# A change to a kernel

A Trainium2 kernel in Tile for eight cores. Each change is traced through the code before it is run; then its result is given, and at the end why.

## The inputs

From the reference program:

~~~python
D_MODEL = 1024
BATCH = 1
SEQ = 1024
DEPTH = 1
CTX_LEN = 256
GRID_W = 64
HEAD_DIM = 64
GQA_HEADS = 8
GQA_KV_HEADS = 2
GQA_GROUP = GQA_HEADS // GQA_KV_HEADS
DIFF_HEADS = 4
DIFF_V_DIM = 2 * HEAD_DIM
MIX_WIDTH = GQA_HEADS * HEAD_DIM + DIFF_HEADS * DIFF_V_DIM
A_Q_COLS = GQA_HEADS * HEAD_DIM
A_KV_COLS = GQA_KV_HEADS * HEAD_DIM
B_QK_COLS = DIFF_HEADS * 2 * HEAD_DIM
B_V_COLS = DIFF_HEADS * DIFF_V_DIM
QKV_COLS = A_Q_COLS + 2 * A_KV_COLS + 2 * B_QK_COLS + B_V_COLS
Q_BLOCK = 128
ROPE_THETA = 10000.0
N_EXPERTS = 32
TOP_K = 4
D_FF = D_MODEL
SWIGLU_ALPHA = 1.702
SWIGLU_LIMIT = 7.0
EXPERT_BLOCK = 128
N_MOD = 6
EPS = 1e-6
kernel_name = 'hybrid_gqa_diffattn_moe_dit_layer'
_drawn_inputs = setup_float32
def setup_float32(seed: int = 0) -> dict:
    key = jax.random.key(0)
    ks = jax.random.split(key, 21)
    f32 = jnp.float32
    nrm = lambda k, shape, s: jax.random.normal(k, shape, f32) * s
    return {
        'x': nrm(ks[0], (BATCH, SEQ, D_MODEL), 1.0),
        'c': nrm(ks[1], (BATCH, D_MODEL), 1.0),
        'ctx': nrm(ks[2], (BATCH, CTX_LEN, D_MODEL), 1.0),
        'c_ctx': nrm(ks[3], (D_MODEL,), 1.0),
        'w_ada': nrm(ks[4], (DEPTH, D_MODEL, N_MOD * D_MODEL), 0.5 * D_MODEL ** -0.5),
        'b_ada': nrm(ks[5], (DEPTH, N_MOD * D_MODEL), 0.02),
        'g_attn': 1.0 + nrm(ks[6], (DEPTH, D_MODEL), 0.05),
        'w_qkv': nrm(ks[7], (DEPTH, D_MODEL, QKV_COLS), D_MODEL ** -0.5),
        'gqa_q_norm': 1.0 + nrm(ks[8], (DEPTH, HEAD_DIM), 0.05),
        'gqa_k_norm': 1.0 + nrm(ks[9], (DEPTH, HEAD_DIM), 0.05),
        'diff_lambda': nrm(ks[10], (DEPTH, 4, HEAD_DIM), 0.1),
        'diff_subln': 1.0 + nrm(ks[11], (DEPTH, DIFF_V_DIM), 0.05),
        'w_o': nrm(ks[12], (DEPTH, MIX_WIDTH, D_MODEL), MIX_WIDTH ** -0.5),
        'g_ffn': 1.0 + nrm(ks[13], (DEPTH, D_MODEL), 0.05),
        'w_router': nrm(ks[14], (DEPTH, D_MODEL, N_EXPERTS), D_MODEL ** -0.5),
        'b_router': nrm(ks[15], (DEPTH, N_EXPERTS), 0.01),
        'w_in': nrm(ks[16], (DEPTH, N_EXPERTS, D_MODEL, 2 * D_FF), D_MODEL ** -0.5),
        'b_in': nrm(ks[17], (DEPTH, N_EXPERTS, 2 * D_FF), 0.02),
        'w_out': nrm(ks[18], (DEPTH, N_EXPERTS, D_FF, D_MODEL), D_FF ** -0.5),
        'b_out': nrm(ks[19], (DEPTH, N_EXPERTS, D_MODEL), 0.02),
        'g_final': 1.0 + nrm(ks[20], (D_MODEL,), 0.05),
    }
def setup_float32(seed=0):
    import zlib
    import numpy as np
    out = dict(_drawn_inputs(seed))
    spreads = {}
    factors = {'g_attn': 5.981,
     'gqa_q_norm': 8.0,
     'gqa_k_norm': 8.0,
     'diff_lambda': 3.655,
     'diff_subln': 3.831,
     'b_router': 21.079,
     'b_in': 23.407,
     'b_out': 29.661,
     'g_ffn': 3.292}
    for name, (base, spread) in spreads.items():
        noise = np.random.default_rng([zlib.crc32(name.encode()), seed]).standard_normal(out[name].shape)
        drawn = base * np.exp(spread * noise) if base else spread * noise
        out[name] = __import__('jax').numpy.asarray(drawn.astype(out[name].dtype))
    for name, factor in factors.items():
        out[name] = (out[name] * factor).astype(out[name].dtype)
    return out
def setup_inputs():
    return {k: jnp.asarray(v).astype(jnp.bfloat16) for k, v in setup_float32(0).items()}
~~~

## The kernel

This version passes the check below. Parts that the changes do not touch are left out, as marked.

~~~python
import math
import numpy as np
import concourse.bass as bass
from concourse import mybir
F32 = mybir.dt.float32
BF = mybir.dt.bfloat16
FR = mybir.dt.float32r
F16 = mybir.dt.float16
U32 = mybir.dt.uint32
ALU = mybir.AluOpType
AF = mybir.ActivationFunctionType
AX = mybir.AxisListType
GROUPS = [list(range(8))]
EPS = 1e-6
CAP = 192
BLKS = [(0, 128), (128, 64)]
def input_shard_spec():
    ex = ("core_a", "core_b", "hbm")
    return {
        "w_in": (None, ex, None, None),
        "b_in": (None, ex, None),
        "w_out": (None, ex, None, None),
        "b_out": (None, ex, None),
    }
def _tables():
    rows = 1024 // 64
    row = np.repeat(np.arange(rows, dtype=np.float32), 64)
    col = np.tile(np.arange(64, dtype=np.float32), rows)
    inv = 10000.0 ** (-np.arange(16, dtype=np.float32) / 16)
    ang = np.stack([row[:, None] * inv, col[:, None] * inv], axis=1).astype(np.float32)
    cos, sin = np.cos(ang), np.sin(ang)
    c = np.stack([cos, cos], axis=2).reshape(1024, 64)
    s = np.stack([-sin, sin], axis=2).reshape(1024, 64)
    f = lambda a: a.reshape(8, 128, 64).transpose(1, 0, 2).reshape(128, 512)
    return np.concatenate([f(c), f(s)], axis=1).astype(np.float32)
def _consts():
    p = np.arange(128, dtype=np.float32)[:, None]
    return np.concatenate(
        [
            np.eye(128, dtype=np.float32),
            np.tile(np.arange(1, CAP + 1, dtype=np.float32)[None, :], (128, 1)),
            p + 1,
# ... lines 43 to 48 stand in the diff
def kernel(tc, ins, outs):
    nc = tc.nc
    V, A, P, T, S = nc.vector, nc.scalar, nc.gpsimd, nc.tensor, nc.sync
    out = outs[0]
    x_in, ctx_in = ins["x"][0], ins["ctx"][0]
    w_ada, b_ada, w_qkv = ins["w_ada"][0], ins["b_ada"][0], ins["w_qkv"][0]
    w_in, w_out = ins["w_in"][0], ins["w_out"][0]
# ... lines 56 to 66 stand in the diff
        def at(name, shape, dt, off):
            return ar.tile(shape, dt, name=name, tag=name, offset=off)
# ... lines 69 to 111 stand in the diff
            A.dma_start(
                out=x_sb[:, 2 + 2 * i : 4 + 2 * i, :],
                in_=x_in[256 * i : 256 * i + 256, :].rearrange("(t p) d -> p t d", p=128),
            )
        S.dma_start(out=gq[:, 0, :], in_=ins["gqa_q_norm"][0].partition_broadcast(128))
        S.dma_start(out=gq[:, 1, :], in_=ins["gqa_k_norm"][0].partition_broadcast(128))
        tabs = at("tabs", [128, 2, 8, 64], F32, 139776)
        S.dma_start(out=tabs[:], in_=tab[:, :].rearrange("p (a t f) -> p a t f", a=2, t=8))
        S.dma_start(out=wa2[:], in_=w_ada[:, bass.ds(pid * 512 + 2048, 512)].rearrange("(k p) c -> p k c", p=128))
        cst = sm.tile([128, NCST - 128], F32, name="cst")
        S.dma_start(out=cst[:], in_=cst_d[:, 128:NCST])
        dl = sm.tile([128, 4, 64], BF, name="dl")
        S.dma_start(out=dl[:], in_=ins["diff_lambda"][0].partition_broadcast(128))
        subg = sm.tile([128, 128], BF, name="subg")
        S.dma_start(out=subg[:], in_=ins["diff_subln"][0].partition_broadcast(128))
        brt = sm.tile([128, 32], BF, name="brt")
        S.dma_start(out=brt[:], in_=ins["b_router"][0].partition_broadcast(128))
        wrt = sm.tile([128, 8, 32], BF, name="wrt")
        S.dma_start(out=wrt[:], in_=ins["w_router"][0].rearrange("(k p) c -> p k c", p=128))
        idf = idf[:]
        iota1 = cst[:, 0:CAP]
# ... lines 133 to 142 stand in the diff
        P.memset(half[:], -0.5)
        zt = sm.tile([128, 1024], BF, name="zt")
        P.memset(zt[:], 0.0)
# ... lines 146 to 162 stand in the diff
        mods = sm.tile([128, 8, 5], F32, name="mods")
        m2r = sm.tile([4, 128], F32, name="m2r")
# ... lines 165 to 181 stand in the diff
                sc4[:, :, 2:4].rearrange("p k v -> p v k"), sf[:], sc4[:, :, 0:2].rearrange("p k v -> p v k"), ALU.subtract
            )
            mp = pp.tile([128, 2, 4], F32, name="mp", tag="mm")
# ... lines 185 to 197 stand in the diff
                    mods[:], mx[:], remote_sem=cc.sems[0], repeat="R p i -> S p R i"
                )
                cc.wait_inc(cc.sems[0], inc, acquire=[mods[:]])
            for t in range(10):
                if t < 2:
                    A.activation(scr[:], x_sb[:, t, :], AF.Square, accum_out=ss[:, t : t + 1])
                tp = pp.tile([128, 8, 128], BF, name="tp", tag="tp")
                for k in range(8):
                    T.transpose(tp[:, k, :], x_sb[:, t, k * 128 : k * 128 + 128], idb[:])
# ... lines 207 to 237 stand in the diff
                        bp[:, 0 : 448 - c0],
                        shh[:, v, k : k + 1].to_broadcast([128, 128]),
                        wq[:, k, c0:448],
                        start=k == 0,
                        stop=k == 7,
                    )
                A.copy(bt[:], bp[:, 0 : 448 - c0])
            mp2 = pp.tile([128, 4, 2], F32, name="mp2", tag="mm")
            for i in range(4):
                for k in range(8):
                    T.matmul(mp2[:, i, :], wa2[:, k, i * 128 : i * 128 + 128], sc4[:, k, 0:4:2], start=k == 0, stop=k == 7)
            m2s = sm.tile([128, 4, 2], F32, name="m2s")
# ... lines 250 to 256 stand in the diff
            with tc.collective(replica_groups=GROUPS, shared_outs=[modrow_d[:, :]], sems=1) as cc:
                inc = cc.remote_dma_broadcast_einops(
                    modrow_d[:, :], m2r[:], remote_sem=cc.sems[0], repeat="R i p -> S (R i) p"
# ... lines 260 to 269 stand in the diff
                        T.matmul(
                            ps[:, 0 : 448 - c0], xT[:, k, t * 128 : t * 128 + 128], w[:, k, :], start=k == 0, stop=k == 7
                        )
                    V.scalar_tensor_tensor(
                        rows[:, t, c0:448],
                        ps[:, 0 : 448 - c0],
                        rs[:, t : t + 1],
                        (bc if t < 2 else bx)[:],
# ... lines 278 to 327 stand in the diff
        x1 = at("x1", [128, 1024], F32, 61440)
        gff = at("gff", [128, 1024], BF, 65536)
        gfi = at("gfi", [128, 1024], BF, 67584)
        S.dma_start(out=wo[:], in_=ins["w_o"][0].rearrange("(k p) c -> p k c", p=128))
        S.dma_start(
            out=rowb[:].rearrange("p a b -> p (a b)"),
            in_=modrow_d[:, :].flatten().partition_broadcast(128),
        )
        S.dma_start(out=gff[:], in_=ins["g_ffn"][0].partition_broadcast(128))
        S.dma_start(out=gfi[:], in_=ins["g_final"][:].partition_broadcast(128))
        S.dma_start(out=boutb[:], in_=b_out.partition_broadcast(128))
        S.dma_start(
            out=y_d[:, :].rearrange("(a p) d -> p a d", p=128), in_=zt[:].unsqueeze(1).to_broadcast([128, 10, 1024])
        )
        chunks = []
        def wchunk(e, kind, h):
            i = len(chunks)
            ct = at(f"wc{i}", [128, 8, 512] if kind < 2 else [128, 4, 1024], BF, 69632 + 8192 * (i % 10))
# ... lines 346 to 363 left out
        mxp = sm.tile([128, 2, 8, 2], F32, name="mxp")
        mxb = sm.tile([128, 16 + 128], BF, name="mxb")
        P.memset(mxb[:], 0.0)
        with tc.psum_pool(name="ps2", bufs=2, reuse_waits="tile") as pp, tc.psum_pool(
            name="ps2b", bufs=3, reuse_waits="tile"
        ) as pst, tc.psum_pool(name="ps2c", bufs=1, reuse_waits="tile") as ppv:
            def maxpass(c, h):
                for i in (4 * h, 4 * h + 2):
                    for q in (i, i + 1):
                        sp = pp.tile([128, 1024], F32, name="sp", tag="sp")
                        for n in range(2):
                            T.matmul(
                                sp[:, n * 512 : n * 512 + 512],
                                qT[c][:, q * 128 : q * 128 + 128],
                                kT[c][:, n * 512 : n * 512 + 512],
# ... lines 379 to 381 left out
                        V.tensor_reduce(mxp[:, c, q, 0:1], sp[:], axis=AX.X, op=ALU.max)
                    sp = pp.tile([128, 1024], F32, name="sp", tag="sp")
                    for n in range(2):
                        T.matmul(
                            sp[:, n * 512 : n * 512 + 256],
                            qT[c][:, (i + n) * 128 : (i + n) * 128 + 128],
                            kT[c][:, 1024:1280],
                            start=True,
                            stop=True,
                        )
                    V.tensor_reduce(
                        mxp[:, c, i : i + 2, 1],
                        sp[:].rearrange("p (n f) -> p n f", n=2)[:, :, 0:256],
                        axis=AX.X,
# ... lines 396 to 406 stand in the diff
                npt[0] += 1
                for kt in range(10):
                    st = pst.tile([128, 512], F32, name="st", tag="st")
                    T.matmul(
                        st[:], kT[c][:, kt * 128 : kt * 128 + 128], qT[c][:, h * 512 : h * 512 + 512], start=True, stop=True
                    )
                    A.activation(pt[:, kt, :], st[:], AF.Exp, scale=0.125)
                v, dv, o0 = ((va, 64, 0), (vb, 128, 64))[c]
                for i in range(4):
                    po = ppv.tile([128, 129], F32, name="po", tag="po")
                    for kt in range(10):
                        T.matmul(
                            po[:, 0 : dv + 1], pt[:, kt, i * 128 : i * 128 + 128], v[:, kt, :], start=kt == 0, stop=kt == 9
                        )
# ... lines 421 to 427 stand in the diff
                    maxpass(*order[n + 1])
                expv(*ch)
        with tc.collective(replica_groups=GROUPS, shared_outs=[recv[:]], sems=1) as cc:
            inc = cc.remote_dma_broadcast_einops(recv[:], send[:], remote_sem=cc.sems[0], rearrange="R p S f -> S p R f")
            cc.wait_inc(cc.sems[0], inc, acquire=[recv[:]])
        lp = sm.tile([128, 2, 64], F32, name="lp")
        V.tensor_tensor(lp[:], dl[:, 0:4:2, :], dl[:, 1:4:2, :], ALU.mult)
        ls = sm.tile([128, 2], F32, name="ls")
        V.tensor_reduce(ls[:], lp[:], axis=AX.X, op=ALU.add)
# ... lines 437 to 450 stand in the diff
            sqd = at("sqd", [128, 4, 128], F32, 0)
            V.tensor_tensor(sqd[:], dd[:], dd[:], ALU.mult)
            s4 = sm.tile([128, 4], F32, name="s4")
            V.tensor_reduce(s4[:], sqd[:], axis=AX.X, op=ALU.add)
            r4 = sm.tile([128, 4], F32, name="r4")
            rsqrt(r4[:], s4[:], 4, 1.0 / 128)
            V.tensor_scalar(r4[:], r4[:], 1.0 - (0.8 - 0.6 * math.exp(0.0)), None, op0=ALU.mult)
            P.tensor_copy(mix[:, 0:512].rearrange("p (r f) -> p r f", r=8), recv[:, :, 0:64])
            for hh in range(4):
# ... lines 460 to 478 stand in the diff
            A.activation(sqx[:], x1[:], AF.Square, accum_out=s1[:])
            r1 = sm.tile([128, 1], F32, name="r1")
            rsqrt(r1[:], s1[:], 1, 1.0 / 1024)
# ... lines 482 to 501 stand in the diff
            lgs = sm.tile([128, 32], F32, name="lgs")
            V.tensor_tensor(lgs[:], lg[:], brt[:], ALU.add)
            m8 = sm.tile([128, 8], F32, name="m8")
            V.max(m8[:], lgs[:])
            ngm = sm.tile([128, 1], F32, name="ngm")
            V.tensor_scalar(ngm[:], m8[:, 0:1], -1.0, None, op0=ALU.mult)
            ex = sm.tile([128, 32], F32, name="ex")
            A.activation(ex[:], lgs[:], AF.Exp, bias=ngm[:])
            gsum = sm.tile([128, 1], F32, name="gsum")
# ... lines 511 to 542 stand in the diff
        with tc.psum_pool(name="ps5", bufs=2, reuse_waits="tile") as pp, tc.psum_pool(
            name="ps5b", bufs=3, reuse_waits="tile"
        ) as pf:
            nslot = [0]
            def ew(name, shape, dt, off):
                nslot[0] += 1
                return at(f"{name}_{nslot[0]}", shape, dt, off)
            def dispatch(e):
                b = e % 2
                base = 154272 if b else 0
                sh = ew("S", [128, 8, CAP], F16, base)
                V.tensor_tensor(
                    sh[:],
                    iota1.unsqueeze(1).to_broadcast([128, 8, CAP]),
                    ptok[:, :, e : e + 1].to_broadcast([128, 8, CAP]),
# ... lines 558 to 560 left out
                for bi, (b0, bn) in enumerate(BLKS):
                    mpp = pp.tile([128, 3], F32, name="mpp", tag="mpp")
                    for j in range(8):
                        T.matmul(mpp[0:bn, :], sh[:, j, b0 : b0 + bn], meta[:, j, e, :], start=j == 0, stop=j == 7)
# ... lines 565 to 583 left out
                    V.scalar_tensor_tensor(
                        isx[0:bn], idf_[0:bn, 0:1], -1.0, idf_[0:bn, 1:2], op0=ALU.add, op1=ALU.add
# ... lines 586 to 588 left out
            def ffn(e, wt, disp):
                base, r = disp
                xgT = ew("xgT", [128, 8, CAP], BF, base + 7168)
                for kk in range(2):
                    tpx = pp.tile([128, 4, CAP], BF, name="tpx", tag="tpx")
                    for k in range(4):
                        for bi, (b0, bn) in enumerate(BLKS):
                            kx = kk * 4 + k
                            T.transpose(tpx[:, k, b0 : b0 + bn], r[bi][2][0:bn, kx * 128 : kx * 128 + 128], idb[0:bn, 0:bn])
                    (A.copy if kk else V.tensor_copy)(xgT[:, kk * 4 : kk * 4 + 4, :], tpx[:])
                act = ew("act", [128, 8, CAP], BF, base + 10240)
                for f in range(8):
                    h, fo = f // 4, (f % 4) * 128
                    hp = pf.tile([128, 2, CAP], F32, name="hp", tag="hp")
                    for gl in range(2):
                        for k in range(8):
                            T.matmul(
                                hp[:, gl, :], wt[gl, h][:, k, fo : fo + 128], xgT[:, k, :], start=k == 0, stop=k == 7
# ... lines 607 to 613 stand in the diff
                    th = wk.tile([128, CAP], F32, name="th")
                    A.activation(th[:], xgl[:], AF.Tanh, scale=0.851)
                    tt = wk.tile([128, CAP], F32, name="tt")
                    V.scalar_tensor_tensor(tt[:], th[:], 1.0, xgl[:], op0=ALU.add, op1=ALU.mult)
                    V.scalar_tensor_tensor(act[:, f, :], xl[:], -6.0, tt[:], op0=ALU.max, op1=ALU.mult)
                for bi, (b0, bn) in enumerate(BLKS):
                    ms, isx, _ = r[bi]
                    ys = ew("ys", [128, 1024], F32, 20480 + 4096 * bi)
                    yb = ew("yb", [128, 1024], BF, 28672 + 2048 * bi)
                    for n in range(2):
                        sl = slice(n * 512, n * 512 + 512)
                        yp = pp.tile([128, 512], F32, name="yp", tag="mpp")
                        for f in range(8):
                            T.matmul(
                                yp[0:bn, :], act[:, f, b0 : b0 + bn], wt[2, f // 4][:, f % 4, sl], start=f == 0, stop=f == 7
                            )
                        V.scalar_tensor_tensor(
                            ys[0:bn, sl], yp[0:bn, :], 0.5, boutb[0:bn, e, sl], op0=ALU.mult, op1=ALU.add
                        )
                        A.mul(yb[0:bn, sl], ys[0:bn, sl], ms[0:bn, 2:3])
                    P.indirect_dma_start(
                        out=y_d[:, :],
                        out_offset=bass.IndirectOffsetOnAxis(ap=isx[0:bn, 0:1], axis=0),
                        in_=yb[0:bn, :],
                        in_offset=None,
                        compute_op=ALU.add,
                    )
# ... lines 641 to 647 stand in the diff
            )
            disp = dispatch(0)
            for e in range(4):
                nxt = dispatch(e + 1) if e < 3 else None
# ... lines 652 to 655 left out
        with tc.psum_pool(name="ps6", bufs=2, reuse_waits="tile") as pp:
            yrs = [at(f"yr{n}", [128, 8, 512], BF, 20480 + 8192 * n) for n in range(2)]
            with tc.collective(replica_groups=GROUPS, shared_outs=[y[:] for y in yrs], sems=2) as cc:
                incs = [
                    cc.remote_dma_broadcast_einops(
                        yrs[n][:],
                        y_d[0:1024, n * 512 : n * 512 + 512],
                        remote_sem=cc.sems[n],
                        rearrange="R (S p) f -> S p R f",
                        sizes=dict(p=128),
# ... lines 666 to 668 left out
                for n in range(2):
                    cc.wait_inc(cc.sems[n], incs[n], acquire=[yrs[n][:]])
            for n in range(2):
                sl = slice(n * 512, n * 512 + 512)
# ... lines 673 to 684 left out
            for n in range(2):
                sl = slice(n * 512, n * 512 + 512)
                V.scalar_tensor_tensor(obs[n][:], x1[:, sl], r9[:], gfi[:, sl], op0=ALU.mult, op1=ALU.mult)
        with tc.collective(replica_groups=GROUPS, shared_outs=[y[:] for y in fins], sems=2) as cc:
            incs = [
                cc.remote_dma_broadcast_einops(fins[n][:], obs[n][:], remote_sem=cc.sems[n], repeat="R p f -> S p R f")
                for n in range(2)
            ]
            for n in range(2):
                cc.wait_inc(cc.sems[n], incs[n], acquire=[fins[n][:]])
        for n in range(2):
            sl = slice(n * 512, n * 512 + 512)
            (S, A)[n].dma_start(out=out[0].rearrange("(r p) d -> p r d", p=128)[:, :, sl], in_=fins[n][:])
~~~

## The check

Each version is built for the chip and then run in the instruction-level simulator with its race detector on. The run must end, and the outputs must be finite and agree with the reference within bounds. A version can fail by a data race, a semaphore race, a deadlock, NaN or inf, wrong values, a read of memory that it has not written, or a refusal by the build. The simulator fills memory that was never written with NaN and refuses most reads of bytes that still belong to an earlier tile. Tile gives a tile its slot at its first write; tiles of one tag take their slots in the order in which the code first writes them, while other ready work may be reordered; a deadlock over slots is found when the kernel is built.

## Change 1, to the kernel above

~~~diff
--- before.py
+++ after.py
@@ -43,6 +43,7 @@
             1025 + p,
             1025 + 128 + p,
             np.tile(np.arange(8, dtype=np.float32)[None, :], (128, 1)),
+            np.triu(np.ones((128, 128), dtype=np.float32)),
         ],
         axis=1,
     ).astype(np.float32)
@@ -56,11 +57,10 @@
     b_in, b_out = ins["b_in"][0], ins["b_out"][0]
     tab = nc.inline_tensor(_tables(), name="rope_tab")
     cst_d = nc.inline_tensor(_consts(), name="const_tab")
-    NCST = 128 + CAP + 3 + 8
+    NCST = 128 + CAP + 3 + 8 + 128
     modrow_d = nc.dram_tensor("modrow", [32, 128], F32)
     h2_d = nc.dram_tensor("h2all", [1024, 1024], BF)
     y_d = nc.dram_tensor("ypart", [1280, 1024], BF)
-    fin_d = nc.dram_tensor("finall", [1024, 1024], BF)
     with tc.sbuf_pool(name="arena", bufs=1) as ar, tc.sbuf_pool(name="sm", bufs=1) as sm, tc.sbuf_pool(
         name="wk", bufs=2
     ) as wk:
@@ -69,43 +69,47 @@
         x_sb = at("x_sb", [128, 10, 1024], BF, 0)
         xT = at("xT", [128, 8, 1280], FR, 20480)
         wx = at("wx", [128, 8, 448], FR, 61440)
-        wcx = at("wcx", [128, 8, 320], FR, 75776)
-        wq = at("wq", [128, 8, 448], BF, 86016)
-        rows = at("rows", [128, 10, 448], F32, 93184)
-        TC = at("TC", [128, 8, 4, 64], F32, 111104)
-        TS = at("TS", [128, 8, 4, 64], F32, 119296)
+        wcx = at("wcx", [128, 8, 384], FR, 75776)
+        wq = at("wq", [128, 8, 448], BF, 88064)
+        rows = at("rows", [128, 10, 448], F32, 95232)
+        TC = at("TC", [128, 8, 2, 64], F32, 113152)
+        TS = at("TS", [128, 8, 2, 64], F32, 117248)
         wa1 = at("wa1", [128, 8, 256], BF, 127488)
         wa2 = at("wa2", [128, 8, 512], BF, 131584)
-        qk = at("qk", [128, 10, 4, 65], FR, 143872)
+        qk = at("qk", [128, 10, 4, 64], FR, 143872)
         qT = [at(f"qT{c}", [128, 1024], FR, 154272 + 4096 * c) for c in range(2)]
         kT = [at(f"kT{c}", [128, 1280], FR, 162464 + 5120 * c) for c in range(2)]
-        vec = sm.tile([128, 128], BF, name="vec")
+        vec = sm.tile([16, 128], BF, name="vec")
+        vec2 = sm.tile([128, 128], BF, name="vec2")
         gq = sm.tile([128, 2, 64], BF, name="gq")
         pid = S.partition_id()
+        warm = sm.tile([128, 1], F32, name="warm")
+        V.memset(warm[:], 0.0)
+        A.activation(warm[:], warm[:], AF.Exp)
         S.dma_start(out=vec[0:8, :], in_=ins["c"][0].rearrange("(a b) -> a b", b=128))
         A.dma_start(out=vec[8:16, :], in_=ins["c_ctx"][:].rearrange("(a b) -> a b", b=128))
         idf = sm.tile([128, 128], F32, name="idf")
         A.dma_start(out=idf[:], in_=cst_d[:, 0:128])
         wa1v = w_ada[:, bass.ds(pid * 256, 256)].rearrange("(k p) c -> p k c", p=128)
         S.dma_start(out=wa1[:, 0:4], in_=wa1v[:, 0:4])
+        xo = sm.tile([128, 1024], BF, name="xo")
+        A.dma_start(out=vec2[0:8, :], in_=ins["g_attn"][0].rearrange("(a b) -> a b", b=128))
         S.dma_start(out=wa1[:, 4:8], in_=wa1v[:, 4:8])
-        xo = sm.tile([128, 1024], BF, name="xo")
-        A.dma_start(out=vec[16:24, :], in_=ins["g_attn"][0].rearrange("(a b) -> a b", b=128))
-        A.dma_start(out=vec[30:94, :], in_=b_in.rearrange("e (a b) -> (e a) b", b=128))
-        S.dma_start(out=vec[24:26, :], in_=b_ada[bass.ds(pid * 256, 256)].rearrange("(a b) -> a b", b=128))
-        S.dma_start(out=vec[26:30, :], in_=b_ada[bass.ds(pid * 512 + 2048, 512)].rearrange("(a b) -> a b", b=128))
+        S.dma_start(out=vec2[8:10, :], in_=b_ada[bass.ds(pid * 256, 256)].rearrange("(a b) -> a b", b=128))
+        S.dma_start(out=vec2[10:14, :], in_=b_ada[bass.ds(pid * 512 + 2048, 512)].rearrange("(a b) -> a b", b=128))
+        A.dma_start(out=vec2[14:78, :], in_=b_in.rearrange("e (a b) -> (e a) b", b=128))
         S.dma_start(out=xo[:], in_=x_in[bass.ds(pid * 128, 128), :])
         A.dma_start(out=x_sb[:, 0:2, :], in_=ctx_in.rearrange("(t p) d -> p t d", p=128))
         wqv = w_qkv.rearrange("(k p) c -> p k c", p=128)
         kv = pid // 4
         dh = pid // 2
         for lo, w, src in (
-            (128, 64, kv * 64 + 512),
+            (64, 64, kv * 64 + 512),
             (192, 64, pid * 64 + 1280),
             (256, 64, kv * 64 + 640),
             (320, 128, dh * 128 + 1792),
             (0, 64, pid * 64),
-            (64, 64, pid * 64 + 768),
+            (128, 64, pid * 64 + 768),
         ):
             S.dma_start(out=wq[:, :, lo : lo + w], in_=wqv[:, :, bass.ds(src, w)])
         for i in range(4):
@@ -133,10 +137,14 @@
         pcol = cst[:, CAP : 1 + CAP]
         trash = [cst[:, 1 + CAP : 2 + CAP], cst[:, 2 + CAP : 3 + CAP]]
         jrow = cst[:, 3 + CAP : 11 + CAP]
+        trih = sm.tile([128, 128], F16, name="trih")
+        onesh = sm.tile([128, 128], F16, name="onesh")
+        P.memset(onesh[:], 1.0)
         idb = sm.tile([128, 128], BF, name="idb")
         idr = sm.tile([128, 128], FR, name="idr")
         idh = sm.tile([128, 128], F16, name="idh")
         V.tensor_copy(idb[:], idf)
+        P.tensor_copy(trih[:], cst[:, 11 + CAP : 139 + CAP])
         V.tensor_copy(idr[:], idf)
         P.tensor_copy(idh[:], idf)
         half = sm.tile([128, 32], F32, name="half")
@@ -146,17 +154,17 @@
         for c in range(2):
             P.memset(qT[c][64:128, :].bitcast(F32), 0.0)
             P.memset(kT[c][64:128, :].bitcast(F32), 0.0)
+            P.memset(kT[c][64:65, :].bitcast(F32), 1.0)
         def rsqrt(dst, src, n, scale):
             tmp = wk.tile([128, n], F32, name="rsq", tag=f"rsq{n}")
             V.tensor_scalar(tmp[:], src, scale, EPS, op0=ALU.mult, op1=ALU.add)
             P.tensor_tensor(dst, tmp[:], half[:, 0:n], ALU.pow)
-        vcol = sm.tile([128, 94], F32, name="vcol")
+        vcol = sm.tile([128, 78], F32, name="vcol")
+        vc = sm.tile([128, 16], F32, name="vc")
         va = sm.tile([128, 10, 65], F16, name="va")
         vb = sm.tile([128, 10, 129], F16, name="vb")
         P.memset(va[:, :, 64:65], 1.0)
         P.memset(vb[:, :, 128:129], 1.0)
-        P.memset(qk[:, :, 0:2, 0:1].bitcast(F32), 0.0)
-        P.memset(qk[:, :, 2:4, 0:1].bitcast(F32), 1.0)
         lam = sm.tile([128, 1], F32, name="lam")
         ss = sm.tile([128, 10], F32, name="ss")
         rs = sm.tile([128, 10], F32, name="rs")
@@ -165,17 +173,17 @@
         av = sm.tile([128, 2, 8], F32, name="av")
         shh = sm.tile([128, 2, 8], F16, name="shh")
         bx = sm.tile([128, 448], F32, name="bx")
-        bc = sm.tile([128, 320], F32, name="bc")
+        bc = sm.tile([128, 384], F32, name="bc")
         with tc.psum_pool(name="ps1", bufs=2) as pp:
-            vps = pp.tile([128, 94], BF, name="vps", tag="tp")
-            T.transpose(vps[:], vec[0:94, :], idb[0:94, 0:94])
-            V.tensor_copy(vcol[:], vps[:])
+            vps = pp.tile([128, 16], BF, name="vps", tag="tp")
+            T.transpose(vps[:], vec[:], idb[0:16, 0:16])
+            V.tensor_copy(vc[:], vps[:])
             e1 = sm.tile([128, 16], F32, name="e1")
-            A.activation(e1[:], vcol[:, 0:16], AF.Exp, scale=-1.0)
+            A.activation(e1[:], vc[:], AF.Exp, scale=-1.0)
             V.tensor_scalar(e1[:], e1[:], 1.0, None, op0=ALU.add)
             V.reciprocal(e1[:], e1[:])
             sf = sm.tile([128, 2, 8], F32, name="sf")
-            V.tensor_tensor(sf[:].rearrange("p v k -> p (v k)"), vcol[:, 0:16], e1[:], ALU.mult)
+            V.tensor_tensor(sf[:].rearrange("p v k -> p (v k)"), vc[:], e1[:], ALU.mult)
             sc4 = sm.tile([128, 8, 4], BF, name="sc4")
             V.tensor_copy(sc4[:, :, 0:2].rearrange("p k v -> p v k"), sf[:])
             V.tensor_tensor(
@@ -185,13 +193,16 @@
             for i in range(2):
                 for k in range(8):
                     T.matmul(mp[:, i, :], wa1[:, k, i * 128 : i * 128 + 128], sc4[:, k, :], start=k == 0, stop=k == 7)
+            vps2 = pp.tile([128, 78], BF, name="vps2", tag="tp")
+            T.transpose(vps2[:], vec2[0:78, :], idb[0:78, 0:78])
+            V.tensor_copy(vcol[:], vps2[:])
             m1s = sm.tile([128, 2, 4], F32, name="m1s")
             V.tensor_copy(m1s[:], mp[:])
             mx = sm.tile([128, 5], F32, name="m1")
             m1 = mx[:, 0:4].rearrange("p (a b) -> p a b", a=2)
             V.tensor_tensor(m1, m1s[:, :, 0:2], m1s[:, :, 2:4], ALU.add)
-            V.tensor_tensor(m1, m1, vcol[:, 24:26].unsqueeze(2).to_broadcast([128, 2, 2]), ALU.add)
-            scr = at("scr", [128, 1024], BF, 93184)
+            V.tensor_tensor(m1, m1, vcol[:, 8:10].unsqueeze(2).to_broadcast([128, 2, 2]), ALU.add)
+            scr = at("scr", [128, 1024], BF, 95232)
             A.activation(scr[:], xo[:], AF.Square, accum_out=mx[:, 4:5])
             with tc.collective(replica_groups=GROUPS, shared_outs=[mods[:]], sems=1) as cc:
                 inc = cc.remote_dma_broadcast_einops(
@@ -207,31 +218,33 @@
                 (V.tensor_copy if t % 2 == 0 else A.copy)(xT[:, :, t * 128 : t * 128 + 128], tp[:])
             V.tensor_copy(ss[:, 2:10], mods[:, :, 4])
             rsqrt(rs[:], ss[:], 10, 1.0 / 1024)
-            for c, g in ((0, 0), (2, 1)):
+            for g in range(2):
                 P.tensor_tensor(
-                    TC[:, :, c, :], tabs[:, 0], gq[:, g, :].unsqueeze(1).to_broadcast([128, 8, 64]), ALU.mult
+                    TC[:, :, g, :], tabs[:, 0], gq[:, g, :].unsqueeze(1).to_broadcast([128, 8, 64]), ALU.mult
                 )
                 for h in range(2):
                     for a in range(2):
                         lo, sw = a * 32 + h * 16, a * 32 + (1 - h) * 16
                         P.tensor_tensor(
-                            TS[:, :, c, lo : lo + 16],
+                            TS[:, :, g, lo : lo + 16],
                             tabs[:, 1, :, lo : lo + 16],
                             gq[:, g, sw : sw + 16].unsqueeze(1).to_broadcast([128, 8, 16]),
                             ALU.mult,
                         )
-                P.tensor_copy(TC[:, :, c + 1, :], tabs[:, 0])
-                P.tensor_copy(TS[:, :, c + 1, :], tabs[:, 1])
             md_ = sm.tile([128, 16, 2], F32, name="md_")
             V.tensor_copy(md_[:].rearrange("p (r i) v -> p r (i v)", i=2), mods[:, :, 0:4])
             md = md_[:]
             for v in range(2):
-                V.scalar_tensor_tensor(av[:, v, :], md[:, 8:16, v], 1.0, vcol[:, 16:24], op0=ALU.add, op1=ALU.mult)
+                V.scalar_tensor_tensor(av[:, v, :], md[:, 8:16, v], 1.0, vcol[:, 0:8], op0=ALU.add, op1=ALU.mult)
                 V.tensor_copy(shh[:, v, :], md[:, 0:8, v])
             for k in range(8):
-                V.tensor_scalar(wcx[:, k, :], wq[:, k, 128:448], av[:, 1, k : k + 1], None, op0=ALU.mult)
-                A.mul(wx[:, k, :], wq[:, k, :], av[:, 0, k : k + 1])
-            for v, (bt, c0) in enumerate(((bx, 0), (bc, 128))):
+                V.tensor_scalar(wcx[:, k, :], wq[:, k, 64:448], av[:, 1, k : k + 1], None, op0=ALU.mult)
+            for k in range(8):
+                if k % 3 == 2:
+                    P.tensor_scalar(wx[:, k, :], wq[:, k, :], av[:, 0, k : k + 1], None, op0=ALU.mult)
+                else:
+                    A.mul(wx[:, k, :], wq[:, k, :], av[:, 0, k : k + 1])
+            for v, bt, c0 in ((1, bc, 64), (0, bx, 0)):
                 bp = pp.tile([128, 448], F32, name="bp", tag="mm")
                 for k in range(8):
                     T.matmul(
@@ -250,7 +263,7 @@
             V.tensor_copy(m2s[:], mp2[:])
             m2 = sm.tile([128, 4], F32, name="m2")
             V.tensor_tensor(m2[:], m2s[:, :, 0], m2s[:, :, 1], ALU.add)
-            V.tensor_tensor(m2[:], m2[:], vcol[:, 26:30], ALU.add)
+            V.tensor_tensor(m2[:], m2[:], vcol[:, 10:14], ALU.add)
             m2p = pp.tile([4, 128], F32, name="m2p", tag="mm")
             T.transpose(m2p[:], m2[:], idf)
             V.tensor_copy(m2r[:], m2p[:])
@@ -260,10 +273,56 @@
                 )
                 cc.wait_inc(cc.sems[0], inc, acquire=[modrow_d[:, :]])
             rv = rows[:].rearrange("p t (c f) -> p t c f", f=64)
-            for g, (t0, t1) in enumerate(((0, 2), (2, 6), (6, 10))):
+            ev = [0]
+            def heads_t(t0, t1, chs):
+                n = t1 - t0
+                for ch in chs:
+                    tq = pp.tile([128, 512], F32, name="tq", tag="tq")
+                    for j in range(n):
+                        T.matmul(tq[0:64, j * 128 : j * 128 + 128], qk[:, t0 + j, ch, :], idr[:], start=True, stop=True)
+                    off = (t0 if ch % 2 else t0 - 2) * 128
+                    dst = (kT if ch % 2 else qT)[ch // 2]
+                    ev[0] += 1
+                    (A.copy if ev[0] % 3 else V.tensor_copy)(dst[0:64, off : off + n * 128], tq[0:64, 0 : n * 128])
+            def rope(t0, half, tab_c, tab_s):
+                u = t0 - 2
+                c0 = 128 * half
+                t1_ = at(f"ropa{t0}{half}", [128, 4, 128], F32, 8192 * (t0 // 6) + 4096 * half)
+                t2_ = at(f"ropb{t0}{half}", [128, 4, 128], F32, 8192 * (t0 // 6) + 4096 * half + 2048)
+                rr = rows[:, t0 : t0 + 4, c0 : c0 + 128]
+                P.tensor_tensor(
+                    t1_[:].rearrange("p t (c f) -> p t c f", f=64),
+                    rr.rearrange("p t (c f) -> p t c f", f=64),
+                    tab_c,
+                    ALU.mult,
+                )
+                if half:
+                    r5 = rr.rearrange("p t (c b h f) -> p t c b h f", c=2, h=2, f=16)
+                    o5 = t2_[:].rearrange("p t (c b h f) -> p t c b h f", c=2, h=2, f=16)
+                    s5 = tab_s.rearrange("p t (b h f) -> p t b h f", h=2, f=16)
+                    for h in range(2):
+                        for c in range(2):
+                            V.tensor_tensor(o5[:, :, c, :, h, :], r5[:, :, c, :, 1 - h, :], s5[:, :, :, h, :], ALU.mult)
+                else:
+                    r5 = rr.rearrange("p t (b h f) -> p t b h f", h=2, f=16)
+                    o5 = t2_[:].rearrange("p t (b h f) -> p t b h f", h=2, f=16)
+                    s5 = tab_s.rearrange("p t c (b h f) -> p t (c b) h f", h=2, f=16)
+                    for h in range(2):
+                        V.tensor_tensor(o5[:, :, :, h, :], r5[:, :, :, 1 - h, :], s5[:, :, :, h, :], ALU.mult)
+                V.tensor_tensor(
+                    qk[:, t0 : t0 + 4, 2 * half : 2 * half + 2, :],
+                    t1_[:].rearrange("p t (c f) -> p t c f", f=64),
+                    t2_[:].rearrange("p t (c f) -> p t c f", f=64),
+                    ALU.add,
+                )
+            s2 = sm.tile([128, 10, 2], F32, name="s2")
+            r2 = sm.tile([128, 10, 2], F32, name="r2")
+            P.memset(s2[:], 1.0)
+            jk = sm.tile([128, 64], F32, name="jk")
+            for t0, t1 in ((0, 2), (2, 6), (6, 10)):
                 n = t1 - t0
                 for t in range(t0, t1):
-                    c0 = 128 if t < 2 else 0
+                    c0 = 64 if t < 2 else 0
                     w = wcx if t < 2 else wx
                     ps = pp.tile([128, 448], F32, name="ps", tag="qkv")
                     for k in range(8):
@@ -278,50 +337,34 @@
                         op0=ALU.mult,
                         op1=ALU.add,
                     )
-                A.copy(va[:, t0:t1, 0:64], rv[:, t0:t1, 4, :])
-                A.copy(vb[:, t0:t1, 0:128], rows[:, t0:t1, 320:448])
-                c0, ns = (2, 1) if g == 0 else (0, 2)
-                nv = rv[:, t0:t1, c0:3:2, :]
-                sq = at(f"sqh{g}", [128, n, ns, 64], F32, 16384 + 2048 * (g % 2))
-                P.tensor_tensor(sq[:], nv, nv, ALU.mult)
-                s2 = wk.tile([128, n, ns], F32, name="s2", tag="s2")
-                V.tensor_reduce(s2[:], sq[:], axis=AX.X, op=ALU.add)
-                r2 = wk.tile([128, n, ns], F32, name="r2", tag="r2")
-                rsqrt(r2[:].rearrange("p a b -> p (a b)"), s2[:].rearrange("p a b -> p (a b)"), n * ns, 1.0 / 64)
-                V.tensor_tensor(nv, nv, r2[:].unsqueeze(3).to_broadcast([128, n, ns, 64]), ALU.mult)
-                if g == 0:
-                    V.tensor_tensor(
-                        qk[:, 0:2, 2, 1:65], rv[:, 0:2, 2, :], gq[:, 1, :].unsqueeze(1).to_broadcast([128, 2, 64]), ALU.mult
-                    )
-                    V.tensor_copy(qk[:, 0:2, 3, 1:65], rv[:, 0:2, 3, :])
+                    for c in range(1 if t < 2 else 0, 2):
+                        A.activation(jk[:], rv[:, t, c, :], AF.Square, accum_out=s2[:, t, c : c + 1])
+                rsqrt(
+                    r2[:, t0:t1].rearrange("p a b -> p (a b)"), s2[:, t0:t1].rearrange("p a b -> p (a b)"), 2 * n, 1.0 / 64
+                )
+                if t0 == 0:
+                    V.tensor_copy(qk[:, 0:2, 3, :], rv[:, 0:2, 3, :])
+                    heads_t(0, 2, (3,))
+                    for t in range(2):
+                        V.scalar_tensor_tensor(
+                            qk[:, t, 1, :], rv[:, t, 1, :], r2[:, t, 1:2], gq[:, 1, :], op0=ALU.mult, op1=ALU.mult
+                        )
+                    heads_t(0, 2, (1,))
                 else:
                     u = t0 - 2
-                    t1_ = at(f"ropa{g}", [128, 4, 256], F32, 8192 * (g - 1))
-                    t2_ = at(f"ropb{g}", [128, 4, 256], F32, 8192 * (g - 1) + 4096)
-                    rr = rows[:, t0:t1, 0:256]
-                    P.tensor_tensor(t1_[:], rr, TC[:, u : u + 4].rearrange("p t c f -> p t (c f)"), ALU.mult)
-                    r5 = rr.rearrange("p t (b h f) -> p t b h f", h=2, f=16)
-                    s5 = TS[:, u : u + 4].rearrange("p t c (b h f) -> p t (c b) h f", h=2, f=16)
-                    o5 = t2_[:].rearrange("p t (b h f) -> p t b h f", h=2, f=16)
-                    for h in range(2):
-                        V.tensor_tensor(o5[:, :, :, h, :], r5[:, :, :, 1 - h, :], s5[:, :, :, h, :], ALU.mult)
-                    V.tensor_tensor(
-                        qk[:, t0:t1, :, 1:65],
-                        t1_[:].rearrange("p t (c f) -> p t c f", f=64),
-                        t2_[:].rearrange("p t (c f) -> p t c f", f=64),
-                        ALU.add,
-                    )
-                for c in range(2):
-                    for ch, dst in ((2 + c, kT[c]), (c, qT[c])):
-                        if ch < 2 and g == 0:
-                            continue
-                        tq = pp.tile([128, 512], F32, name="tq", tag="tq")
-                        for j in range(n):
-                            T.matmul(
-                                tq[0:65, j * 128 : j * 128 + 128], qk[:, t0 + j, ch, :], idr[:], start=True, stop=True
-                            )
-                        off = (t0 if ch >= 2 else t0 - 2) * 128
-                        A.copy(dst[0:65, off : off + n * 128], tq[0:65, 0 : n * 128])
+                    rope(
+                        t0,
+                        1,
+                        tabs[:, 0, u : u + 4].unsqueeze(2).to_broadcast([128, 4, 2, 64]),
+                        tabs[:, 1, u : u + 4],
+                    )
+                    heads_t(t0, t1, (3, 2))
+                    nv = rv[:, t0:t1, 0:2, :]
+                    V.tensor_tensor(nv, nv, r2[:, t0:t1].unsqueeze(3).to_broadcast([128, n, 2, 64]), ALU.mult)
+                    rope(t0, 0, TC[:, u : u + 4], TS[:, u : u + 4])
+                    heads_t(t0, t1, (1, 0))
+                P.tensor_copy(va[:, t0:t1, 0:64], rv[:, t0:t1, 4, :])
+                A.copy(vb[:, t0:t1, 0:128], rows[:, t0:t1, 320:448])
         wo = at("wo", [128, 8, 1024], BF, 20480)
         rowb = at("rowb", [128, 4, 1024], F32, 36864)
         boutb = at("boutb", [128, 4, 1024], BF, 53248)
@@ -396,11 +439,11 @@
                         op=ALU.max,
                     )
                 j = c * 8 + 4 * h
-                V.tensor_tensor(mxb[:, j : j + 4], mxp[:, c, 4 * h : 4 * h + 4, 0], mxp[:, c, 4 * h : 4 * h + 4, 1], ALU.max)
+                V.tensor_tensor(mxb[:, 64 + j : 68 + j], mxp[:, c, 4 * h : 4 * h + 4, 0], mxp[:, c, 4 * h : 4 * h + 4, 1], ALU.max)
                 rp = pst.tile([128, 512], F32, name="rp", tag="st")
                 for n in range(4):
                     T.matmul(rp[:, n * 128 : n * 128 + 128], mxb[:, j + n : j + n + 128], idb[:], start=True, stop=True)
-                A.mul(qT[c][0:1, h * 512 : h * 512 + 512], rp[0:1, :], -1.0)
+                A.mul(qT[c][64:65, h * 512 : h * 512 + 512], rp[64:65, :], -1.0)
             npt = [0]
             def expv(c, h):
                 pt = at(f"pt{c}{h}", [128, 10, 512], F16, 10240 * (npt[0] % 2))
@@ -421,7 +464,7 @@
                     rec = wk.tile([128, 1], F32, name="rec", tag="rec")
                     V.reciprocal(rec[:], po[:, dv : dv + 1])
                     A.mul(send[:, 4 * h + i, o0 : o0 + dv], po[:, 0:dv], rec[:])
-            order = [(0, 0), (0, 1), (1, 0), (1, 1)]
+            order = [(1, 0), (1, 1), (0, 0), (0, 1)]
             maxpass(*order[0])
             for n, ch in enumerate(order):
                 if n + 1 < 4:
@@ -437,14 +480,14 @@
         A.activation(ls[:], ls[:], AF.Exp)
         V.tensor_tensor(lam[:], ls[:, 1:2], ls[:, 0:1], ALU.subtract)
         V.tensor_scalar(lam[:], lam[:], -(0.8 - 0.6 * math.exp(0.0)), None, op0=ALU.add)
-        gt_all = at("gt_all", [4, 8, 128], F32, 16384)
+        gtok = sm.tile([128, 8, 4], F32, name="gtok")
         with tc.psum_pool(name="ps3", bufs=2, reuse_waits="tile") as pp:
             dd = at("dd", [128, 4, 128], F32, 154272)
             mix = at("mix", [128, 1024], F16, 156320)
             mixT = at("mixT", [128, 8, 128], F16, 158368)
-            h2 = at("h2", [128, 1024], F32, 160416)
+            h2 = at("h2", [128, 1024], FR, 160416)
             h2b = at("h2b", [128, 1024], BF, 164512)
-            h2T = at("h2T", [128, 8, 128], F32, 166560)
+            h2T = at("h2T", [128, 8, 128], FR, 166560)
             V.scalar_tensor_tensor(
                 dd[:], recv[:, 1:8:2, 64:192], lam[:], recv[:, 0:8:2, 64:192], op0=ALU.mult, op1=ALU.add
             )
@@ -460,19 +503,22 @@
                 V.scalar_tensor_tensor(
                     mix[:, 512 + hh * 128 : 640 + hh * 128], dd[:, hh, :], r4[:, hh : hh + 1], subg[:], op0=ALU.mult, op1=ALU.mult
                 )
-            mt = pp.tile([128, 8, 128], F16, name="mt", tag="a")
-            for k in range(8):
-                T.transpose(mt[:, k, :], mix[:, k * 128 : k * 128 + 128], idh[:])
-            A.copy(mixT[:, 0:4], mt[:, 0:4])
-            V.tensor_copy(mixT[:, 4:8], mt[:, 4:8])
+            for kk in range(2):
+                mt = pp.tile([128, 4, 128], F16, name="mt", tag="a")
+                for k in range(4):
+                    kx = 4 * kk + k
+                    T.transpose(mt[:, k, :], mix[:, kx * 128 : kx * 128 + 128], idh[:])
+                (V.tensor_copy if kk else A.copy)(mixT[:, 4 * kk : 4 * kk + 4], mt[:])
             A2 = rowb[:, 2, :]
             V.scalar_tensor_tensor(A2, A2, 1.0, gff[:], op0=ALU.add, op1=ALU.mult)
+            pws = [pp.tile([128, 512], F32, name=f"pw{n}", tag="b") for n in range(2)]
+            for kk in range(2):
+                for n in range(2):
+                    for k in range(4 * kk, 4 * kk + 4):
+                        T.matmul(pws[n][:], mixT[:, k, :], wo[:, k, n * 512 : n * 512 + 512], start=k == 0, stop=k == 7)
             for n in range(2):
                 sl = slice(n * 512, n * 512 + 512)
-                pw = pp.tile([128, 512], F32, name="pw", tag="b")
-                for k in range(8):
-                    T.matmul(pw[:], mixT[:, k, :], wo[:, k, sl], start=k == 0, stop=k == 7)
-                V.tensor_tensor(x1[:, sl], pw[:], rowb[:, 0, sl], ALU.mult)
+                V.tensor_tensor(x1[:, sl], pws[n][:], rowb[:, 0, sl], ALU.mult)
                 V.tensor_tensor(x1[:, sl], x1[:, sl], xo[:, sl], ALU.add)
             s1 = sm.tile([128, 1], F32, name="s1")
             sqx = at("sqx", [128, 1024], F32, 2048)
@@ -482,20 +528,20 @@
             for n in range(2):
                 sl = slice(n * 512, n * 512 + 512)
                 V.scalar_tensor_tensor(h2[:, sl], x1[:, sl], r1[:], A2[:, sl], op0=ALU.mult, op1=ALU.mult)
-                V.tensor_tensor(h2[:, sl], h2[:, sl], rowb[:, 1, sl], ALU.add)
-                A.copy(h2b[:, sl], h2[:, sl])
+                V.tensor_tensor(h2[:, sl], h2[:, sl].bitcast(F32), rowb[:, 1, sl], ALU.add)
+                A.copy(h2b[:, sl], h2[:, sl].bitcast(F32))
             with tc.collective(replica_groups=GROUPS, shared_outs=[h2_d[:, :]], sems=1) as cc:
                 inc = cc.remote_dma_broadcast_einops(
                     h2_d[:, :], h2b[:], remote_sem=cc.sems[0], repeat="R p f -> S (R p) f"
                 )
                 cc.wait_inc(cc.sems[0], inc, acquire=[h2_d[:, :]])
-            wrf = sm.tile([128, 8, 32], F32, name="wrf")
+            wrf = sm.tile([128, 8, 32], FR, name="wrf")
             P.tensor_copy(wrf[:], wrt[:])
             lg = pp.tile([128, 32], F32, name="lg", tag="c")
             for n in range(2):
                 ht = pp.tile([128, 4, 128], F32, name="ht", tag="b")
                 for k in range(4):
-                    T.transpose(ht[:, k, :], h2[:, (4 * n + k) * 128 : (4 * n + k) * 128 + 128], idf)
+                    T.matmul(ht[:, k, :], h2[:, (4 * n + k) * 128 : (4 * n + k) * 128 + 128], idr[:], start=True, stop=True)
                 A.copy(h2T[:, 4 * n : 4 * n + 4], ht[:])
             for k in range(8):
                 T.matmul(lg[:], h2T[:, k, :], wrf[:, k, :], start=k == 0, stop=k == 7)
@@ -511,32 +557,27 @@
             V.scalar_tensor_tensor(ex[:], lgs[:], m8[:, 3:4], ex[:], op0=ALU.is_ge, op1=ALU.mult, accum_out=gsum[:])
             V.reciprocal(gsum[:], gsum[:])
             V.tensor_scalar(ex[:], ex[:], gsum[:], None, op0=ALU.mult)
-            gtp = pp.tile([32, 128], F32, name="gtp", tag="c")
-            T.transpose(gtp[:], ex[:], idf)
-            gts = sm.tile([32, 128], F32, name="gts")
-            V.tensor_copy(gts[:], gtp[:])
-            with tc.collective(replica_groups=GROUPS, shared_outs=[gt_all[:]], sems=1) as cc:
+            with tc.collective(replica_groups=GROUPS, shared_outs=[gtok[:]], sems=1) as cc:
                 inc = cc.remote_dma_broadcast_einops(
-                    gt_all[:], gts[:], remote_sem=cc.sems[0], rearrange="R (S e) t -> S e R t", sizes=dict(e=4)
-                )
-                cc.wait_inc(cc.sems[0], inc, acquire=[gt_all[:]])
-        gtok = sm.tile([128, 8, 4], F32, name="gtok")
+                    gtok[:], ex[:], remote_sem=cc.sems[0], rearrange="R p (S e) -> S p R e", sizes=dict(e=4)
+                )
+                cc.wait_inc(cc.sems[0], inc, acquire=[gtok[:]])
         ptok = sm.tile([128, 8, 4], F32, name="ptok")
+        mskh = sm.tile([128, 8, 4], F16, name="mskh")
         meta = sm.tile([128, 8, 4, 3], F16, name="meta")
         with tc.psum_pool(name="ps4", bufs=1, reuse_waits="tile") as pp:
-            gf = gt_all[:].rearrange("e r t -> e (r t)")
-            msk = at("msk", [4, 1024], F32, 154272)
-            cum = at("cum", [4, 1024], F32, 158368)
-            V.tensor_scalar(msk[:], gf, 0.0, None, op0=ALU.is_gt)
-            V.tensor_tensor_scan(cum[:], msk[:], msk[:], 0.0, ALU.add, ALU.bypass)
-            V.tensor_tensor(cum[:], cum[:], msk[:], ALU.mult)
-            gp = pp.tile([128, 8, 4], F32, name="gp")
+            V.tensor_scalar(mskh[:], gtok[:], 0.0, None, op0=ALU.is_gt)
             cp = pp.tile([128, 8, 4], F32, name="cp")
-            for j in range(8):
-                T.transpose(gp[:, j, :], gt_all[:, j, :], idf[0:4, 0:4])
-                T.transpose(cp[:, j, :], cum[:, j * 128 : j * 128 + 128], idf[0:4, 0:4])
-            V.tensor_copy(gtok[:], gp[:])
-            V.tensor_copy(ptok[:], cp[:])
+            T.matmul(cp[:], trih[:], mskh[:], start=True, stop=False)
+            for j in range(7):
+                T.matmul(
+                    cp[:, j + 1 : 8, :],
+                    onesh[:],
+                    mskh[:, j : j + 1, :].to_broadcast([128, 7 - j, 4]),
+                    start=False,
+                    stop=j == 6,
+                )
+            V.tensor_tensor(ptok[:], cp[:], mskh[:], ALU.mult)
             P.tensor_copy(meta[:, :, :, 0], pcol.unsqueeze(2).to_broadcast([128, 8, 4]))
             P.tensor_copy(meta[:, :, :, 1], jrow.unsqueeze(2).to_broadcast([128, 8, 4]))
             V.tensor_copy(meta[:, :, :, 2], gtok[:])
@@ -607,7 +648,7 @@
                             )
                     xgl = wk.tile([128, CAP], F32, name="xgl")
                     V.tensor_scalar(
-                        xgl[:], hp[:, 0, :], vcol[:, 30 + e * 16 + f : 31 + e * 16 + f], 7.0, op0=ALU.add, op1=ALU.min
+                        xgl[:], hp[:, 0, :], vcol[:, 14 + e * 16 + f : 15 + e * 16 + f], 7.0, op0=ALU.add, op1=ALU.min
                     )
                     xl = wk.tile([128, CAP], F32, name="xl")
                     V.tensor_scalar(xl[:], hp[:, 1, :], bl1[:, e * 8 + f : e * 8 + f + 1], 8.0, op0=ALU.add, op1=ALU.min)
@@ -641,7 +682,7 @@
             bl1 = sm.tile([128, 32], F32, name="bl1")
             V.tensor_scalar(
                 bl1[:].rearrange("p (e f) -> p e f", e=4),
-                vcol[:, 30:94].rearrange("p (e g f) -> p e g f", e=4, g=2)[:, :, 1, :],
+                vcol[:, 14:78].rearrange("p (e g f) -> p e g f", e=4, g=2)[:, :, 1, :],
                 1.0,
                 None,
                 op0=ALU.add,
~~~

### Trace

**Step 1. The diff in order.**
- `_consts` gains a 128-column `np.triu`; `NCST` grows by 128; `fin_d` goes.
- Arena: `wcx` is 384 wide, `wq`, `rows`, `TC`, `TS` move, `TC`/`TS` have 2 channels, `qk` has 64 columns.
- `vec` splits into `vec` (16 rows) and `vec2` (78 used rows); `vcol` indices shift by 16; `warm` is new.
- Columns are reordered to qA, kA, qB, kB, vA, vB.
- `trih`, `onesh` appear; `kT` row 64 is memset to 1; `bc` widens; some `wx` scaling moves to GpSimd.
- QKV loop: `heads_t`, `rope`, squares by `accum_out` into `s2`.
- Attention: max row moves from 0 to 64; chunk order changes.
- Post-attention: `mt` halved, two `pws` groups interleaved, `h2`/`h2T`/`wrf` become float32r.
- Router: `ex` is sent directly to `gtok`; the scan becomes matmuls into `cp`.
- `vcol` 30 becomes 14 in the FFN.

**Step 2. Constants.** Columns are 128 + 192 + 3 + 8 + 128 = 459, equal to `NCST`. `cst` starts at column 128, so `jrow` is 195:203 and the triangle is 203:331. The read `cst[:, 11 + CAP : 139 + CAP]` is 203:331, and `cst` is 331 wide. It matches.

**Step 3. Do the arena tiles overlap?** `wx` 61440+14336=75776. `wcx` takes 8·384·4=12288, to 88064. `wq` 7168, to 95232. `rows` 17920, to 113152. `TC` 4096, to 117248; `TS` to 121344, below `wa1` at 127488. `qk` takes 10240, to 154112, below 154272. `scr` at 95232 shares bytes with `rows`, but its last use is in the t < 2 trips, before the first write of `rows` in code. The rope tiles cover 0 to 16384 with `t0 // 6` equal to 0 and 1, over `x_sb`, whose transposes precede them. Names `ropa20`, `ropa21`, `ropa60`, `ropa61` are distinct. In `sm`, growth is about 1.5 KiB; the total cannot be formed because some tiles are left out.

**Step 4. Vectors.** `vec` rows 0:8 and 8:16 are both loaded, and the transpose reads 16. `vec2` rows 0:8, 8:10, 10:14 and 14:78 are loaded, and `vec2[0:78, :]` is read. Users: `vcol[:, 0:8]` is g_attn, `8:10` and `10:14` are b_ada, `14 + e * 16 + f` reaches 14+48+7=69 for the gate, and `bl1` takes 14:78. `vcol` is written before `m1` uses it. `idb` is copied before either transpose. No stale index remains among printed lines.

**Step 5. Column order against consumers.** Offset 64 holds `kv * 64 + 512` (kA) and 128 holds `pid * 64 + 768` (qB). `heads_t` sends odd channels to `kT`, even to `qT`, index `ch // 2`: 0 to qT[0], 1 to kT[0], 2 to qT[1], 3 to kT[1]. For context, c0 = 64: `ps` uses 384 columns, `wcx` is `wq[:, k, 64:448]`, `bc` is 384 wide and filled from `wq[:, k, c0:448]` with `v` = 1. Offsets for keys are t0·128: 0, 256, 768; for queries 0 and 512. All 1280 and 1024 columns are filled.

**Step 6. Norm and rope.** Is `s2` read unwritten? Context trips write only c = 1, and `P.memset(s2[:], 1.0)` covers c = 0. If `accum_out` added to old content, that 1.0 would spoil sums; but `ss` and `mx[:, 4:5]` are filled by the same form, and no memset of `ss` stands among the printed lines. The ScalarE table page describes a sum of the instruction's results along the free dimension, so an overwrite is the consistent reading. Does the parameter `half` of `rope` hide the pow tile? `rsqrt` closes over the outer `half`, and `rope` never calls `rsqrt`. Half 1: `r5[:, :, c, :, 1 - h, :]` is [128,4,2,16], as is `s5[:, :, :, h, :]`. Half 0: (c b) gives 4, against b = 4 from 128 columns. `nv` is rescaled after its squares and before `rope(t0, 0, ...)`. Half 1 touches columns 128:256 only. Context kA takes `r2` and `gq` in one instruction. `qk` channels 0 and 2 at t < 2 are never read.

**Step 7. The max row.** `kT` rows 64:128 are zeroed, then row 64 is set to 1; both on GpSimd over the same bytes, which Tile orders as a write after a write. `heads_t` writes rows 0:64 only. In `maxpass`, `qT` row 64 of the current half is still 0, so scores are plain. Maxima go to `mxb[:, 64 + j : 68 + j]`; the stationary slice starts at j + n, so output row 64 is column j + n + 64. For j = 12, n = 3 the slice ends at 143, within 144. `rp[64:65, :]` goes to `qT[c][64:65, ...]`, the row where `kT` holds 1. The new `order` runs each chunk once, and `expv` chooses `v` and `o0` by `c`. The shift lands correctly.

**Step 8. PSUM use.** `ps1` has tags tp, mm, tq, qkv, two buffers each and one bank apiece: 8 banks, with `vps2` in tp. In `ps3`, tag b holds `pw0` and `pw1`, two slots. Their groups are open together, so would one `start` clear the other's bits? The Trainium skill's PSUM page confines the clear to one bank, and the tiles lie in separate banks. `ht` reuses them after `x1` has read both.

**Step 9. Float32r router.** `h2` is written as FR twice and read through `bitcast(F32)`; `h2T` is produced by `A.copy` as FR, and `wrf` comes exactly from bf16. Operands of both matmuls share the dtype. Can rounding flip the top four? The logits have a spread near 3; the skill does not give the precision of float32r. Upstream `mixT` is F16 and QKV already uses FR, so noise of similar size may already reach the logits. A few near ties could flip; this stays a modest risk.

**Step 10. Gate exchange.** `ex` is [128,32]; `"R p (S e) -> S p R e"` with e = 4 gives [128,8,4], the shape of `gtok`. Core S gets its four experts of every R. `wait_inc` acquires `gtok` before `mskh` reads it. `gtok` is in `sm` with one buffer, so no earlier tile owns those bytes. The block removed with `gt_all` leaves no printed reader.

**Step 11. Positions.** `trih[k, m]` is 1 for k ≤ m, so the first matmul gives inclusive counts within each block and sets the bits of all 32 columns. Then j = 0 adds block 0's total to blocks 1..7, j = 3 adds to 4..7, j = 6 adds to block 7. Output and moving shapes are both [128, 7−j, 4]. Does column block 0, closed only with `stop=False`, matter? The PSUM page says `last_mm` has no observable effect and permits a synchronised mid-group read. Counts are at most 1024, exact in fp32. `ptok` is count times mask with one PSUM input, in the old token order 128j + p.

**Step 12. New operands.** `P.tensor_scalar` reads `wq`, `av` and writes `wx`, all SBUF. GpSimd touches no PSUM: `va` comes from `rows`. `V.tensor_copy` and `A.copy` drain `tq`. `fin_d` has no printed reader; the ending uses `fins`.

**Step 13. Forecast.** No certain fault was found. The remaining risks are router rounding, the open `stop` of `cp`, and unseen space. The riskiest new access is the read of `rp[64:65, :]`, closed by the write at `mxb[:, 64 + j : 68 + j]`. A pass is forecast.

Verdict before the run: it passes the check (chance of passing: 81 in 100).

### Result

The version passed the check.

## Why change 1 passed

A near version deadlocked:

~~~text
concourse.bass_interp.DeadlockException: Deadlock detected!
Tile scr_239 (needed by I-240, InstActivation from kernel.py::206) is waiting for a slot of tag 'scr' (without tag= or offset=, a tile's tag is its name) of pool 'arena' (bufs=1); live tiles on the bytes of that tag's free slots: wq_107.
Tile wo_676 (needed by I-682, InstDMACopy from kernel.py::374) is waiting for a slot of tag 'wo' (without tag= or offset=, a tile's tag is its name) of pool 'arena' (bufs=1); live tiles on the bytes of that tag's free slots: xT_104.
[cut]
~~~

From that version to this one:

~~~diff
--- before.py
+++ after.py
@@ -203,5 +203,5 @@
             V.tensor_tensor(m1, m1s[:, :, 0:2], m1s[:, :, 2:4], ALU.add)
             V.tensor_tensor(m1, m1, vcol[:, 8:10].unsqueeze(2).to_broadcast([128, 2, 2]), ALU.add)
-            scr = at("scr", [128, 1024], BF, 93184)
+            scr = at("scr", [128, 1024], BF, 95232)
             A.activation(scr[:], xo[:], AF.Square, accum_out=mx[:, 4:5])
             with tc.collective(replica_groups=GROUPS, shared_outs=[mods[:]], sems=1) as cc:
~~~

The tightest place is `scr`. Widening `wcx` to 384 moves `wq` to 88064; at 7168 bytes per partition it ends at 95232. `scr = at("scr", [128, 1024], BF, 95232)` starts exactly there and, among the tiles of the QKV phase, shares bytes only with `rows`, whose first write comes after `scr`'s last use. The weight chunks placed from 69632 upward reach these bytes too, but only later in the code.

The near version kept `scr` at 93184, the old end of `wq` (86016 + 7168). There its 2048 bytes fill 93184 to 95232, the last 2048 bytes of `wq`. The message says so: `scr_239` waits and the live tile is `wq_107`.

That wait cannot end. The waiting instruction is the `A.activation(scr[:], xo[:], AF.Square, accum_out=mx[:, 4:5])`, which also fills the column of `mx` sent to `mods`. The reads of `wq` into `wcx` and `wx` need `av`, which comes from `mods`. The call `cc.wait_inc` executes nothing itself, but because it lists `mods` in `acquire`, this core's later reads of `mods` wait for the counts that the sends of `mx` add. The bias matmuls also read `wq`, and they need `shh`, which comes from `mods` as well. So `wq` is released only after the activation that waits for it.

`wo_676` waiting on `xT_104` is likely downstream: the last reads of `xT` are QKV matmuls that need `wx` or `wcx`.

The deciding rule is in the message and the check: a tile gets its bytes at its first write, once no live tile holds them. The earlier kernel was protected because `wq` ended at 93184.

On a chip. No chip run of this version is shown, and a pass in the simulator leaves that open.

The trace in hindsight. The forecast was right. Step 3 decided it: its sums put the end of `wq` at 95232, the start of `scr`. It named only the overlap with `rows`, though, and never asked what `scr` would wait for if it reached into `wq`, so the cycle through `mx` and `mods` went unseen.



Step 6 took the overwriting `accum_out` as a reading. The pass bears it out in the simulator: in the printed lines `ss[:, 0:2]` and `mx[:, 4:5]` are not written before their `accum_out`, and adding to never-written NaN would have failed the check. Step 9 guessed at the logits' spread and left the float32r precision open; the pass shows only that on these inputs the rounding keeps the outputs within the bounds. The `sm` space total rested on left-out lines, and the build settles it. Step 11's `stop` doubt was closed from the PSUM page; the simulator also accepts it.

To carry over. When a change resizes tiles at hand-set arena offsets, recompute the end of each moved tile against every later tile placed there, scratch included. Where bytes overlap, check that the earlier tile's last readers do not depend on the later tile's first write.
